# A change to a kernel

A Trainium2 kernel in raw Bass. Each change is traced through the code before it is run; then its result is given, and at the end why.

## The inputs

From the reference program:

~~~python
D_MODEL = 1024
BATCH = 1
SEQ = 512
DEPTH = 1
GRID_W = 64
CTX_LEN = 256
EPS = 1e-6
N_MOD = 6
HG_HEADS = 8
HG_DK = 128
HG_DV = 128
HG_WIDTH = HG_HEADS * HG_DK
HG_CHUNK = 32
CONV_WIDTH = D_MODEL
CONV_K = 3
N_HEADS = 16
N_KV_HEADS = 4
HEAD_DIM = 64
GQA_GROUP = N_HEADS // N_KV_HEADS
ATTN_WIDTH = N_HEADS * HEAD_DIM
KV_WIDTH = N_KV_HEADS * HEAD_DIM
Q_BLOCK = 128
ROPE_THETA = 10000.0
ATTN_SCALE = HEAD_DIM ** -0.5
N_BRANCHES = 3
IN_SPLITS = (HG_WIDTH,) * 5 + (CONV_WIDTH,) * 3 + (ATTN_WIDTH, KV_WIDTH, KV_WIDTH) + (D_MODEL,) * N_BRANCHES
IN_WIDTH = 5 * HG_WIDTH + 3 * CONV_WIDTH + ATTN_WIDTH + 2 * KV_WIDTH + N_BRANCHES * D_MODEL
N_EXPERTS = 16
EXPERT_FF = 1024
CAPACITY_FACTOR = 2
DEPTH_2 = 2
N_MIXERS = 2
N_LAYERS_A = (DEPTH_2 + 1) // 2
N_LAYERS_B = DEPTH_2 // 2
MLA_HEADS = 8
QK_NOPE = 128
QK_ROPE = 64
V_DIM = 128
Q_LORA = 384
KV_LORA = 256
SWA_HEADS = 16
SWA_KV_HEADS = 4
SWA_HEAD_DIM = 64
WINDOW = 128
D_FF = 4 * D_MODEL
BLOCK_Q = 128
def setup_inputs(seed=0):
    out = dict(first_inputs(seed))
    for name, value in second_inputs(seed + 1).items():
        if name != "x":
            out[name + "_2"] = value
    return out
def setup_inputs(seed=0):
    import zlib
    import numpy as np
    out = dict(_drawn_inputs(seed))
    spreads = {}
    factors = {'ctx': 6.885,
     'c_ctx': 2.835,
     'norm2_g': 2.966,
     'hg_norm_g': 4.711,
     'q_norm_g': 8.0,
     'k_norm_g': 8.0,
     'g_mix_2': 6.463,
     'mla_g_q_2': 8.0,
     'mla_g_kv_2': 8.0,
     'swa_b_qkv_2': 8.0,
     'swa_sinks_2': 145.909,
     'swa_b_o_2': 31.294}
    for name, (base, spread) in spreads.items():
        noise = np.random.default_rng([zlib.crc32(name.encode()), seed]).standard_normal(out[name].shape)
        drawn = base * np.exp(spread * noise) if base else spread * noise
        out[name] = jnp.asarray(drawn.astype(out[name].dtype))
    for name, factor in factors.items():
        out[name] = (out[name] * factor).astype(out[name].dtype)
    return out
~~~

## The kernel

This version passes the check below. Parts that the changes do not touch are left out, as marked.

~~~python
import numpy as np
import concourse.bass as bass
from concourse import mybir
from contextlib import ExitStack
P = 128
D = 1024
KT = D // P
T = 512
TC = 256
TA = T + TC
NT, NC_, NA = T // P, TC // P, TA // P
HG = 8
# ... lines 13 to 16 left out
LEVELS = (64, 32, 16, 8, 4, 2, 1)
# ... lines 18 to 22 left out
QT, KVT = QL // P, KVL // P
# ... lines 24 to 39 left out
V_GF, V_GQ, V_GKV, V_BQKV, V_BO, V_QN, V_KN = 256, 264, 267, 269, 281, 289, 290
N_VEC = 384
# ... lines 42 to 79 left out
    where, turn, before, last, count = [], [], [], {}, {}
# ... lines 81 to 114 left out
G_SQKV = G_MV + 8
G_FIN = G_SQKV + 12
def build(nc, stream, vecs, cst, hcst, acst, iota, x, ctxt, router, pos, sinks, bv, out):
# ... lines 118 to 120 left out
    with ctx:
# ... lines 122 to 126 left out
        xT = sb("xT", [P, KT, T])
        hT = sb("hT", [P, KT, T])
        C = sb("C", [P, N_CST])
        V = sb("V", [P, N_VEC])
# ... lines 131 to 135 left out
        rstd = sb("rstd", [P, T])
# ... lines 137 to 140 left out
        PS = ctx.enter_context(nc.psum_tensor("PS", [P, 8, 512], fp32))
        def area(at, *shape):
            n = int(np.prod(shape))
            assert at + n <= arena_n, (at + n, arena_n)
            v = arena[:, at:at + n]
            names = "abcd"[:len(shape)]
            if len(shape) == 1:
                return v
            return v.rearrange(f"p ({' '.join(names)}) -> p {' '.join(names)}",
                               **{k: s for k, s in zip(names[1:], shape[1:])})
# ... lines 151 to 159 left out
        ident = C[:, C_ID:C_ID + P]
        ones = C[:, C_ONE:C_ONE + P]
# ... lines 162 to 165 left out
        mm_done = sem("mm_done")
        evac_done = sem("evac_done")
# ... lines 168 to 171 left out
        n_x, n_ac, n_sq, n_ss, n_r, n_h, n_mod = (sem(n) for n in ("n_x", "n_ac", "n_sq", "n_ss", "n_r", "n_h", "n_mod"))
# ... lines 173 to 197 left out
        def bank_wait(pe, g, first_free=2):
            if isinstance(g, int) and g < 2:
                return
            pe.wait_ge(evac_done, g - 1)
        def gemm(pe, g, gp, su, per, tiles, rhs, kt=KT, ncol=T, units=None, cols=512, waits=True, ready=None):
            kpu = UNIT // cols
            for n, c0 in enumerate(tiles):
                bank = (gp + n) % 2
                bank_wait(pe, g + n)
# ... lines 207 to 214 left out
        def gemm_tok(pe, g, gp, su, tok, toks, c0, ncol, kt=KT, cols=512):
            kpu = UNIT // cols
            bank = gp % 2
            bank_wait(pe, g)
# ... lines 219 to 224 left out
        def evac(act, g, gp, dst, n=T, func=ACT.Copy, w=None, **kw):
            act.wait_ge(mm_done, g + 1)
            src = PS[:, gp % 2, 0:n]
            if w is not None:
                src = src.rearrange("p (a b) -> p a b", b=w)
            nc.scalar.activation(dst, src, func, **kw).then_inc(evac_done, 1)
        def norm_pe(pe, use, sq, kt=KT, n=T):
            for k in range(kt):
                pe.wait_ge(n_sq, NSQ[use] + k + 1)
                mm(PS[:, 7, 0:n], ones, sq[:, k, 0:n], k == 0, k == kt - 1, n_ss if k == kt - 1 else None)
        def norm_act(act, use, src, sq, kt=KT, n=T, ready=None):
            if ready is not None:
                act.wait_ge(*ready)
            for k in range(kt):
                nc.scalar.activation(sq[:, k, 0:n], src[:, k, 0:n], ACT.Square).then_inc(n_sq, 1)
            act.wait_ge(n_ss, NSS[use] + 1)
            if use > 0:
                act.wait_ge(n_h, NH[use])
# ... lines 243 to 245 left out
            nc.scalar.activation(rstd[:, 0:n], rstd[:, 0:n], ACT.Exp, scale=-0.5).then_inc(n_r, 1)
        def norm_dve(v, use, src, dst, g=None, kt=KT, n=T):
            v.wait_ge(n_r, NR[use + 1])
            v.drain()
            for k in range(kt):
                if g is None:
                    nc.vector.tensor_tensor(dst[:, k, 0:n], src[:, k, 0:n], rstd[:, 0:n], ALU.mult)\
                        .then_inc(n_h, 1)
                else:
                    nc.vector.scalar_tensor_tensor(dst[:, k, 0:n], src[:, k, 0:n], g(k), rstd[:, 0:n],
                                                   ALU.mult, ALU.mult).then_inc(n_h, 1)
        def norm_shift(act, use, dst, row, sh, n=T):
            for k in range(KT):
                act.wait_ge(n_h, NH[use] + k + 1)
                nc.scalar.activation(dst[:, k, 0:n], dst[:, k, 0:n], ACT.Identity,
                                     scale=gsc[:, row, k:k + 1], bias=sh[:, k:k + 1]).then_inc(n_mod, 1)
        CORNERS = ((0, 0), (1, 1), (0, 1), (1, 0))
        def squares_early(act, use, part, flip, corner):
            x_, h_ = halves_of(xT, 4 * part, flip), halves_of(hT, 4 * part, flip)
            for i, c in enumerate(CORNERS):
                if i:
                    act.wait_ge(n_x, NX[use] + 3 * part + i)
                else:
                    act.wait_ge(*corner)
                nc.scalar.activation(h_[c], x_[c], ACT.Square).then_inc(n_sq, 1)
        def first_sums(v, use, flip):
            h_ = halves_of(hT, 0, flip)
            v.wait_ge(n_sq, NSQ[use] + 4)
            nc.vector.tensor_tensor(h_[0, 1], h_[0, 1], h_[1, 1], ALU.add)
            nc.vector.tensor_tensor(h_[0, 0], h_[0, 0], h_[1, 0], ALU.add)
        def later_sum(v, use, flip, c):
            a, b = halves_of(hT, 0, flip)[0, c], halves_of(hT, 4, flip)[c, c]
            v.drain()
            v.wait_ge(n_sq, NSQ[use] + 5 + c)
            nc.vector.tensor_tensor(a, a, b, ALU.add).then_inc(n_ac, 1)
        def sums_early(pe, use, flip):
            a, b = halves_of(hT, 0, flip), halves_of(hT, 4, flip)
            for n, c in enumerate((1, 0)):
                pe.wait_ge(n_ac, NAC[use] + 2 - n)
                for i in range(2):
                    mm(PS[:, 2 + n, 0:HN], ones, a[0, c][:, i, :], i == 0, False)
                pe.wait_ge(n_sq, NSQ[use] + 7 + n)
                for i in range(2):
                    mm(PS[:, 2 + n, 0:HN], ones, b[1 - c, c][:, i, :], False, i == 1, n_ss if i else None)
        def scales_early(act, use, flip):
            for n, c in enumerate((1, 0)):
                r = rstd[:, HN * (c ^ flip):HN * (c ^ flip) + HN]
                if n == 0:
                    act.wait_ge(n_h, NH[use])
                    act.drain()
                act.wait_ge(n_ss, NSS[use] + n + 1)
                nc.scalar.activation(r, PS[:, 2 + n, 0:HN], ACT.Ln, bias=epsb, scale=1.0 / D)
                act.drain()
                nc.scalar.activation(r, r, ACT.Exp, scale=-0.5).then_inc(n_r, 1)
        def norm_halves(v, use):
            low, high = slice(0, HN), slice(HN, T)
            for n, cols in enumerate((high, low)):
                v.wait_ge(n_r, NR[use] + n + 1)
                v.drain()
                for k in range(KH):
                    nc.vector.tensor_tensor(hT[:, k, cols], xT[:, k, cols], rstd[:, cols], ALU.mult).then_inc(n_h, 1)
            for cols in (low, high):
                nc.vector.tensor_tensor(hT[:, KH:KT, cols], xT[:, KH:KT, cols],
                                        rstd[:, cols].unsqueeze(1).broadcast_to([P, KH, HN]), ALU.mult)\
                    .then_inc(n_h, 1)
        def shift_halves(act, use, row, sh):
            low, high = slice(0, HN), slice(HN, T)
            for n, (k0, cols) in enumerate(((0, high), (0, low), (KH, low), (KH, high))):
                for i in range(KH):
                    k = k0 + i
                    act.wait_ge(n_h, NH[use] + (KH * n + i + 1 if n < 2 else 2 * KH + n - 1))
                    nc.scalar.activation(hT[:, k, cols], hT[:, k, cols], ACT.Identity,
                                         scale=gsc[:, row, k:k + 1], bias=sh[:, k:k + 1]).then_inc(n_mod, 1)
        def ahead(*counts):
            return [sum(counts[:i]) for i in range(len(counts) + 1)]
        KTS = (KT, KT, KT, 0, KT, KVT, QT, KT, KT, KT, KT)
        NSQ = ahead(*KTS)
        NH = ahead(KT, KT, KT, 0, KT, KVT, QT, 10, KT, 10, 2 * KT)
        NSS = ahead(1, 1, 2, 0, 1, 1, 1, 2, 2, 2, 2)
        NR = ahead(1, 1, 2, 0, 2, 1, 1, 2, 2, 2, 2)
        NX = ahead(0, 0, 6, 0, 0, 0, 0, 6, 6, 6, 6)
        NAC = ahead(1, 0, 2, 0, 2, 0, 0, 2, 2, 2, 2)
        NM_ALL = ahead(KT, KT, KT, 0, KT, 0, 0, 2 * KT, KT, 2 * KT, 0)
        NM = {use: NM_ALL[use] for use in (0, 1, 2, 4, 7, 8, 9)}
        epsb = st8[:, 31:32]
        HN = T // 2
        KH = KT // 2
# ... lines 333 to 381 left out
        def start_pe(pe):
# ... lines 383 to 388 left out
            for k in range(KT):
                g = G_X + k
                bank_wait(pe, g)
# ... lines 392 to 394 left out
                ins.then_inc(mm_done, 1)
            pe.wait_ge(cs_ok, 2)
            first(pe, ada_sel)
            def select(c):
                pe.wait_ge(evac_done, chunk_turn(c) + 1)
# ... lines 400 to 404 left out
            def chunk(c):
                g = chunk_turn(c)
                pe.wait_ge(evac_done, chunk_turn(c - 2) + 1 if c >= 2 else G_X + KT + c - 1)
# ... lines 408 to 418 left out
            pe.wait_ge(n_ac, 1)
# ... lines 420 to 423 left out
            for k in range(KT):
                if k >= 2:
                    pe.wait_ge(evac_done, G_CTX + k - 1)
# ... lines 427 to 429 left out
                ins.then_inc(mm_done, 1)
# ... lines 431 to 435 left out
        def chunk_evac(act, c):
            act.wait_ge(mm_done, chunk_turn(c) + 1)
            act.wait_ge(ada_sel, c)
            nc.scalar.activation(arow[:, c % 2, :], PS[:, c % 2, :], ACT.Copy).then_inc(evac_done, 1)
        def squares_act(act, use, src, sq, n=T):
            for k in range(KT):
                nc.scalar.activation(sq[:, k, 0:n], src[:, k, 0:n], ACT.Square).then_inc(n_sq, 1)
        def scale_act(act, use, n=T):
            act.wait_ge(n_ss, use + 1)
            if use > 0:
                act.wait_ge(n_h, NH[use])
# ... lines 447 to 449 left out
            nc.scalar.activation(rstd[:, 0:n], rstd[:, 0:n], ACT.Exp, scale=-0.5).then_inc(n_r, 1)
        def start_act(act):
            act.wait_ge(vec_t, 3)
            nc.scalar.activation(V[:, :], PS[:, 6, 0:N_VEC], ACT.Copy).then_inc(vec_ok, 1)
# ... lines 454 to 469 left out
            for k in range(KT):
                act.wait_ge(mm_done, G_CTX + k + 1)
                nc.scalar.activation(cT[:, k, :], PS[:, 2 + k % 2, 0:TC], ACT.Copy).then_inc(evac_done, 1)
# ... lines 473 to 480 left out
        def start_dve(v):
# ... lines 482 to 485 left out
            for k in range(1, KT):
                v.wait_ge(n_sq, k + 1)
                v.drain()
                ins = nc.vector.tensor_tensor(hT[:, 0, :], hT[:, 0, :], hT[:, k, :], ALU.add)
            ins.then_inc(n_ac, 1)
# ... lines 491 to 499 left out
        def halves_of(x, j, flip=0):
            return {(r, c): x[:, j + 2 * r:j + 2 * r + 2, HN * (c ^ flip):HN * (c ^ flip) + HN]
                    for r in range(2) for c in range(2)}
# ... lines 503 to 594 left out
        def corner_act(act, n, func=ACT.Copy):
            act.wait_ge(p_p, 7 * n + 5)
            nc.scalar.activation(quad_out(n)[0][:, :, 0:HN], part_bank(0), func).then_inc(p_c, 1)
        def turned_sums(v, ready):
            B = halves(hT)
            v.wait_ge(w_pair[2], 1)
            v.wait_ge(n_mod, ready + KH)
# ... lines 602 to 646 left out
        def ends_dve(v, n):
# ... lines 648 to 651 left out
            nc.vector.tensor_tensor(low[:, :, HN:T], part_u(n, 1), part_bank(1), ALU.add).then_inc(p_d, 1)
            v.wait_ge(p_p, 7 * n + 7)
            nc.vector.tensor_tensor(high[:, :, 0:HN], part_u(n, 1), part_bank(2), ALU.add).then_inc(p_d, 1)
# ... lines 655 to 756 left out
        def square_sum(pe, h):
            pe.wait_ge(h_sq, h + 1)
            nc.tensor.matmul(PS[:, 7, :], ones, hsq, start=True, stop=True).then_inc(h_ss, 1)
# ... lines 760 to 809 left out
        def hgrn_pe(pe):
            first(pe, h_ss)
            pe.wait_ge(n_mod, NM[0] + KH)
# ... lines 813 to 824 left out
        def gate_act(act, h):
# ... lines 826 to 832 left out
            nc.scalar.activation(hsq, hsq, ACT.Ln, bias=1.0).then_inc(h_sl, 1)
            act.wait_ge(h_sm, h + 1)
            nc.scalar.activation(hsq, hsq, ACT.Exp).then_inc(h_sg, 1)
        def prep_act(act, h, d):
# ... lines 837 to 843 left out
            nc.scalar.activation(hL[:, d, :], hL[:, d, :], ACT.Ln, bias=1.0).then_inc(h_l, 1)
# ... lines 845 to 847 left out
        def level_act(act, h, lv):
            act.wait_ge(h_d, NL * h + lv + 1)
            nc.scalar.activation(hW[:, lv % 3, :, :], hW[:, lv % 3, :, :], ACT.Exp).then_inc(h_w, 1)
# ... lines 851 to 854 left out
        def head_act(act, h):
# ... lines 856 to 862 left out
            nc.scalar.activation(hKo[:, 0, :], hKo[:, 0, :], ACT.Exp).then_inc(h_ko, 1)
            level_act(act, h, 2)
            nc.scalar.activation(hKo[:, 1, :], hX[:, KEY_B, :], ACT.Exp).then_inc(h_ko, 1)
            nc.scalar.activation(hQ[:, 1, :], hQ[:, 1, :], ACT.Exp)
            nc.scalar.activation(hT_[:, :, :], hT_[:, :, :], ACT.Exp).then_inc(h_e, 1)
# ... lines 868 to 874 left out
            nc.scalar.activation(hW[:, 1, :, :], hz[:, :, 0:T], ACT.Exp).then_inc(h_k, 1)
# ... lines 876 to 900 left out
            nc.scalar.activation(hr, hr, ACT.Exp, scale=-0.5).then_inc(h_r, 1)
# ... lines 902 to 918 left out
        def decays_dve(v, h, d):
            key, decay = (KEY_F, DECAY_F) if d == 0 else (KEY_B, DECAY_B)
            z, L, X = hz[:, d, :], hL[:, d, :], hX[:, decay, :]
# ... lines 922 to 938 left out
        def factors_dve(v, lv):
            L = LEVELS[lv]
            def half(a, b, side):
# ... lines 942 to 1105 left out
        def item_act(act, s):
            if s < NI:
# ... lines 1108 to 1113 left out
                nc.scalar.activation(r, r, ACT.Exp, scale=-0.5).then_inc(q_r, 1)
# ... lines 1115 to 1127 left out
        def kv_pe(pe, j):
            g, u = G_QKV + j, UNIT_OF["K", 0]
            bank = 2 + j % 2
            if j >= 2:
                pe.wait_ge(evac_done, g - 1)
# ... lines 1133 to 1151 left out
        def kv_act(act, j):
            g = G_QKV + j
            act.wait_ge(mm_done, g + 1)
# ... lines 1155 to 1159 left out
            nc.scalar.activation(dst, src, ACT.Copy).then_inc(evac_done, 1)
# ... lines 1161 to 1262 left out
        def keys_dve(v):
            v.drain()
            half = TA // 2
# ... lines 1266 to 1272 left out
        def swap_halves(pool, gqa_scores):
            for j in range(KT):
# ... lines 1275 to 1277 left out
                elif j == 0:
                    pool.wait_ge(evac_done, G_QKV + 6)
# ... lines 1280 to 1393 left out
        def gqa_score(u, S):
            j, half, e, b = gqa_unit(u)
# ... lines 1396 to 1404 left out
        def gqa_dest(u, c, tb):
            j, half, e, b = gqa_unit(u)
            return (PT[:, (u // 4) % 2, e, 3 * c:3 * c + 3, b * P:(b + 1) * P],
                    tb[:, 0:HK].rearrange("p (a b) -> p a b", b=P))
        def gqa_value(pe, i):
            j, half = i // 2, i % 2
# ... lines 1411 to 1440 left out
        def quad_parts(pe, n, after=None):
# ... lines 1442 to 1457 left out
        def merge_act(act):
            for b in range(3):
                for k in range(2):
# ... lines 1461 to 1471 left out
                    nc.scalar.activation(high[:, :, 0:HN], high[:, :, 0:HN], ACT.Sigmoid).then_inc(g_ok, 1)
# ... lines 1473 to 1558 left out
        def residual_dve(v, n0, gate, tmp, use, ready=None, before_last=None):
            for n in (n0, n0 + 1):
                part = n - n0
                x_ = halves_of(xT, 4 * part)
# ... lines 1563 to 1611 left out
        def copy_x(act, j):
            act.wait_ge(x_turned, j + 1)
            nc.scalar.activation(xT[:, j, :], PS[:, TURN_BANK[j % 4], :], ACT.Copy).then_inc(x_copied, 1)
# ... lines 1615 to 1640 left out
        def turn_h2(pe, i):
            g = G_H2T + i
            bank_wait(pe, g)
            for k in range(4):
                kk = 4 * (i % 2) + k
                ins = nc.tensor.transpose(PS[:, g % 2, k * P:(k + 1) * P],
                                          hT[:, kk, (i // 2) * P:(i // 2 + 1) * P], ident)
            ins.then_inc(mm_done, 1)
# ... lines 1649 to 1651 left out
        def route_pe(pe):
# ... lines 1653 to 1674 left out
            pe.wait_ge(evac_done, G_H2T + 8)
# ... lines 1676 to 1682 left out
        def route_act(act):
# ... lines 1684 to 1687 left out
            nc.scalar.activation(aff[:, :, :], aff[:, :, :], ACT.Exp).then_inc(r_ex, 1)
# ... lines 1689 to 1793 left out
        def experts_pe(pe):
# ... lines 1795 to 1806 left out
            pe.wait_ge(n_ac, NAC[4] + 1)
            mm(PS[:, 3, :], ones, pt[:, 0, :], True, True, n_ss)
        def plain_sums(pe, k0):
            for k in range(k0, k0 + 2):
                pe.wait_ge(n_sq, NSQ[4] + k + 1)
                mm(PS[:, 2, :], ones, hT[:, k, :], k == 0, k == KT - 1)
        def pair_act(act, p, after):
# ... lines 1814 to 1819 left out
            for c in range(2):
# ... lines 1821 to 1823 left out
                nc.scalar.activation(ys[:, c * 512:(c + 1) * 512], PS[:, c, :], ACT.Copy,
                                     scale=wsel[:, bass.ds(p, 1)]).then_inc(e_ys, 1)
# ... lines 1826 to 1853 left out
        def experts_dve(v):
# ... lines 1855 to 1860 left out
            for k in range(KT + 2):
# ... lines 1862 to 1868 left out
                v.wait_ge(n_sq, NSQ[4] + j + 1)
                if j == 0:
                    nc.vector.tensor_scalar(pt[:, 0, :], hT[:, j, :], st8[:, 8:9], None, ALU.mult)
                else:
                    v.drain()
                    ins = nc.vector.scalar_tensor_tensor(pt[:, 0, :], hT[:, j, :], st8[:, 8 + j:9 + j], pt[:, 0, :],
                                                         ALU.mult, ALU.add)
            ins.then_inc(n_ac, 1)
        def final_norm_act(act):
            for k in range(KT):
                act.wait_ge(e_acc, 2 + 8 * (NPAIR - 1) + k + 1)
                nc.scalar.activation(hT[:, k, :], xT[:, k, :], ACT.Square).then_inc(n_sq, 1)
            act.wait_ge(n_ac, NAC[4] + 2)
            act.wait_ge(n_h, NH[4])
            act.drain()
            nc.scalar.activation(rstd[:, :], pt[:, 0, :], ACT.Ln)
            act.drain()
            nc.scalar.activation(rstd[:, :], rstd[:, :], ACT.Exp, scale=-0.5).then_inc(n_r, 1)
            r1 = pt[:, 1, :]
            nc.scalar.activation(r1, PS[:, 2, :], ACT.Ln, bias=epsb, scale=1.0 / D)
            act.drain()
            nc.scalar.activation(r1, r1, ACT.Exp, scale=-0.5).then_inc(n_r, 1)
        def final_norm_dve(v):
            fn = lambda k: V[:, V_FN + k:V_FN + k + 1]
            both = pt[:, 0, :]
            v.wait_ge(n_ss, NSS[4] + 1)
            nc.vector.tensor_scalar(pt[:, 1, :], PS[:, 2, :], EPS / D, EPS * EPS, ALU.mult, ALU.add)
            v.drain()
            nc.vector.scalar_tensor_tensor(both, PS[:, 3, :], 1.0 / D, pt[:, 1, :], ALU.mult, ALU.add).then_inc(n_ac, 1)
            v.wait_ge(n_r, NR[4] + 1)
            v.drain()
            for k in range(KT):
                nc.vector.scalar_tensor_tensor(hT[:, k, :], xT[:, k, :], fn(k), rstd[:, :], ALU.mult, ALU.mult)\
                    .then_inc(n_h, 1)
            v.wait_ge(n_r, NR[4] + 2)
            v.drain()
            for k in range(KT):
                nc.vector.scalar_tensor_tensor(xT[:, k, :], xT[:, k, :], fn(k), pt[:, 1, :], ALU.mult, ALU.mult)
# ... lines 1907 to 1915 left out
        vt = area(14336, NT, D)
# ... lines 1917 to 1926 left out
        def angles_dve(v):
# ... lines 1928 to 1938 left out
            for i, (shift, turn) in enumerate(((np.pi / 2, 0.25), (0.0, 0.0))):
# ... lines 1940 to 1966 left out
        def mla_pe(pe):
            gemm(pe, G_MD, G_MD, U_MD, 0, (0, 128, 256), hT, ready=NM[4])
            norm_pe(pe, 5, sqb, kt=KVT)
            gemm(pe, G_MD + 3, G_MD + 3, U_MD, 0, (384,), hT, waits=False)
            pend[0] += 2
            gemm(pe, G_MD + 4, G_MD + 4, U_MD + 2, 0, (0, 128), hT)
            pend[0] += 2
            pe.wait_ge(n_h, NH[6])
            gemm(pe, G_MK, G_MK, U_MK, 0, range(0, 512, P), ckv, kt=KVT, cols=1024)
            norm_pe(pe, 6, sqb, kt=QT)
            gemm(pe, G_MK + 4, G_MK + 4, U_MK, 0, range(512, D, P), ckv, kt=KVT, cols=1024, waits=False)
            pend[0] += 1
            pe.wait_ge(evac_done, G_MD + 6)
            rotate_pe(pe, 0)
            pe.wait_ge(n_h, NH[7])
            for c in range(3):
                gemm(pe, G_MQ + 4 * c, G_MQ + 4 * c, U_MQ + c, 0, (0, 128, 256, 384), cq, kt=QT)
                pend[0] += 1
                if c:
                    if c == 1:
                        pe.wait_ge(evac_done, G_MQ + 4)
# ... lines 1988 to 1990 left out
            for m in range(NT):
                for c in range(2):
                    g = G_MV + 2 * m + c
                    gemm_tok(pe, g, g, U_MV, ckv, (m * P,), c * 512, 512, kt=KVT, cols=1024)
            pend[0] += 1
            flush(pe)
        def small_squares(act, use, src, kt):
            for k in range(kt):
                nc.scalar.activation(sqb[:, k, :], src[:, k, :], ACT.Square).then_inc(n_sq, 1)
        def small_scale(act, use, kt):
            act.wait_ge(n_ss, NSS[use] + 1)
            act.wait_ge(n_h, NH[use])
            act.drain()
            nc.scalar.activation(rstd[:, :], PS[:, 7, :], ACT.Ln, bias=epsb, scale=1.0 / (kt * P))
            act.drain()
            nc.scalar.activation(rstd[:, :], rstd[:, :], ACT.Exp, scale=-0.5).then_inc(n_r, 1)
        def mla_act(act):
            dst = [ckv[:, 0, :], ckv[:, 1, :], cq[:, 0, :], cq[:, 1, :], cq[:, 2, :], kr]
            take = lambda j: evac(act, G_MD + j, G_MD + j, dst[j])
# ... lines 2010 to 2020 left out
            for j in range(4):
                evac(act, G_MK + j, G_MK + j, kn[:, j, :])
            small_scale(act, 6, QT)
            for j in range(4, 8):
                evac(act, G_MK + j, G_MK + j, kn[:, j, :])
            angles_act(act)
            for j in range(12):
                evac(act, G_MQ + j, G_MQ + j, qr[:, j, :] if j < 4 else qn[:, j - 4, :])
            for j in range(8):
                evac(act, G_MV + j, G_MV + j, vt[:, j // 2, (j % 2) * 512:(j % 2 + 1) * 512])
        def mla_dve(v):
            nc.vector.memset(causal[:, 0:T - P], 0.0)
            nc.vector.tensor_copy(causal[:, T - P:T], C[:, C_CAUS:C_CAUS + P])
            norm_dve(v, 5, ckv, ckv, lambda k: V[:, V_GKV + k:V_GKV + k + 1], kt=KVT)
            norm_dve(v, 6, cq, cq, lambda k: V[:, V_GQ + k:V_GQ + k + 1], kt=QT)
# ... lines 2036 to 2042 left out
        def mla_score(u, S):
            it, qb = u // NT, u % NT
            w = (qb + 1) * P
            q = slice(qb * P, w)
            for c in range(2):
                nc.tensor.matmul(S[:, c, 0:w], qn[:, 2 * it + c, q], kn[:, 2 * it + c, 0:w], start=True, stop=False)
            for c in range(2):
                r = slice(64 * c, 64 * c + 64)
# ... lines 2051 to 2075 left out
        mla_att_pe, mla_att_act, mla_att_dve, mla_out, _ = attention(
            "mla", 16, 2, mla_score, mla_chunk, mla_dest, [list(range(4 * i, 4 * i + 4)) for i in range(4)],
            mla_value, lambda it: [(qn[:, 2 * it + c, :], OB2[c]) for c in range(2)],
            lambda u, h, S: (Pb2[:, u % 2, h, 0:(u % NT + 1) * P], S[:, h, 0:(u % NT + 1) * P]),
            lambda u, h: Pb2[:, u % 2, h, 0:(u % NT + 1) * P], mla_maximum, float((NOPE + ROPE_D) ** -0.5))
        QF = 16
        T_fh = area(0, 2, 4, KH, HN)
        Sw = area(8192, 2, 4, KH, HN)
        Xc = area(16384, 2, 2, 2, HN)
# ... lines 2085 to 2090 stand in the diff
                    (2, 1, 0), (2, 1, 1), (1, 3, 0), (1, 3, 1), (2, 2, 0), (2, 2, 1), (2, 3, 0), (2, 3, 1)]
        N_F1 = sum(1 for f in FF_ORDER if f[0] == 1)
        def bank_of(q, b):
            return PS[:, 4 * (q % 2) + b, :].rearrange("p (a b) -> p a b", a=2)
        def corner_done(q):
            L, n = q // QF, q % QF
            kind = FF_ORDER[n][0]
            before = sum(1 for f in FF_ORDER[:n + 1] if f[0] == kind)
            return (q_ca, N_F1 * L + before) if kind == 1 else (q_cd, (QF - N_F1) * L + before)
        def quad_pe(pe, q, u, X, Tt, top=None, rest=None, late=None):
            A, B = weight_blocks(u), halves(X, 1)
            S = Sw[:, q % 2, :, :, :]
            def product(n, bank, w, x, fresh):
                for i in range(2):
                    for k in range(KH):
                        last = i == 1 and k == KH - 1
                        mm(PS[:, 4 * (q % 2) + bank, i * HN:(i + 1) * HN], w[:, k, i * P:(i + 1) * P], x[:, k, :],
                           fresh and i == 0 and k == 0, last, q_p if last else None, skip_group_check=True)
            unit_wait(pe, u)
            if q >= 2:
                pe.wait_ge(*corner_done(q - 2))
# ... lines 2112 to 2117 left out
            if q >= 2:
                pe.wait_ge(q_d, 4 * (q - 2) + 4)
# ... lines 2120 to 2138 left out
            pe.wait_ge(q_d, 4 * q + 1)
            product(7, 2, A[1, 1], Tt[:, 3, :, :], False)
            pend[0] += 2
        def quad_act(act, q):
            if q >= 2:
                act.wait_ge(q_d, 4 * (q - 2) + 2)
# ... lines 2145 to 2159 left out
        def moving_sums(v, X, Tt, ready=None):
            B = halves(X, 1)
            for i, (t, a, b) in enumerate(((0, B[0, 1], B[0, 0]), (2, B[1, 1], B[0, 1]),
# ... lines 2163 to 2168 left out
        def quad_mid(v, q):
            v.wait_ge(q_x, 2 * q + 2)
            v.wait_ge(q_p, 7 * q + 3)
            nc.vector.tensor_tensor(Uq[:, 0, :, :], Xc[:, q % 2, 1, :, :], bank_of(q, 2), ALU.add).then_inc(q_d, 1)
            v.wait_ge(q_p, 7 * q + 4)
            nc.vector.tensor_tensor(Uq[:, 1, :, :], Xc[:, q % 2, 0, :, :], bank_of(q, 3), ALU.add).then_inc(q_d, 1)
        def ff_pe(pe, L, use):
            for n, (kind, kc, part) in enumerate(FF_ORDER):
                q, u, t0 = QF * L + n, U_FF[L] + 2 * n, 20 * L
                if kind == 1:
                    first_use = n == 0
                    quad_pe(pe, q, u, hT, T_h, (n_mod, NM[use] + KH) if first_use else None,
                            t0 if first_use else None, (n_mod, NM[use] + 2 * KT) if first_use else None)
                else:
# ... lines 2183 to 2189 stand in the diff
                q = QF * L + n
                quad_act(act, q)
                if kind == 1:
                    act.wait_ge(q_p, 7 * q + 5)
                    nc.scalar.activation(fh[:, kc % 2, 4 * part:4 * part + 2, HN:T], bank_of(q, 0), ACT.Relu)\
# ... lines 2195 to 2201 stand in the diff
            c21, c22 = f[:, 2:4, HN:T], f[:, 2:4, 0:HN]
            def square(c):
                return nc.vector.scalar_tensor_tensor(c, c, 0.0, c, ALU.max, ALU.mult)
            nc.vector.tensor_tensor(c22, Uq[:, 1, :, :], Uq[:, 0, :, :], ALU.add)
            v.wait_ge(q_p, 7 * q + 6)
            nc.vector.tensor_tensor(c12, Uq[:, 1, :, :], bank_of(q, 1), ALU.add).then_inc(q_d, 1)
            v.wait_ge(*corner_done(q))
            nc.vector.tensor_tensor(c11, c11, c11, ALU.mult)
            v.drain()
# ... lines 2211 to 2213 left out
            nc.vector.tensor_tensor(c21, Uq[:, 1, :, :], bank_of(q, 2), ALU.add).then_inc(q_d, 1)
# ... lines 2215 to 2219 left out
        def add_to_x(v, L, q, part, use=None):
            def gated(c, r, half, done=None):
                for i in range(2):
                    j = 4 * part + 2 * r + i
                    x_ = xT[:, j, HN * (1 - half):HN * (1 - half) + HN]
                    ins = nc.vector.scalar_tensor_tensor(x_, c[:, i, :], mod2[:, 48 * L + 40 + j:48 * L + 41 + j], x_,
# ... lines 2226 to 2228 left out
            final = None if use is None else n_x
# ... lines 2230 to 2237 left out
            nc.vector.tensor_tensor(Uq[:, 2, :, :], Uq[:, 1, :, :], bank_of(q, 1), ALU.add).then_inc(q_d, 1)
# ... lines 2239 to 2241 left out
                later_sum(v, use, 1, 1)
            v.wait_ge(q_p, 7 * q + 7)
            nc.vector.tensor_tensor(Uq[:, 1, :, :], Uq[:, 1, :, :], bank_of(q, 2), ALU.add).then_inc(q_d, 1)
            v.drain()
            gated(Uq[:, 1, :, :], 1, 0, final)
            v.drain()
        def ff_dve(v, L, use):
            for n, (kind, kc, part) in enumerate(FF_ORDER):
# ... lines 2250 to 2255 stand in the diff
                if n + 1 < QF:
                    weight_sums(v, q + 1, u + 2)
                v.drain()
                if kind == 1:
                    relu_squares(v, L, n, q, kc, part)
                    if part == 1:
                        moving_sums(v, fh[:, kc % 2, :, :], T_fh[:, kc % 2, :, :, :])
                else:
                    add_to_x(v, L, q, part, use + 1 if kc == 3 else None)
# ... lines 2265 to 2271 left out
        def swa_qkv_pe(pe):
            for j in range(12):
                g, su = G_SQKV + j, U_SQKV + 2 * min(j // 4, 2)
                if j < 10:
                    gemm(pe, g, g, su, 0, ((j % 4) * P,), hT, ready=NM[8] if j == 0 else None)
                else:
                    t0 = (j - 10) * 2 * P
                    gemm_tok(pe, g, g, su, hT, (t0, t0 + P), 256, 256)
# ... lines 2280 to 2282 left out
        def swa_qkv_act(act):
            for j in range(12):
                g = G_SQKV + j
                if j < 10:
                    dst = qn[:, j, :] if j < 8 else kl2[:, j - 8, :]
                    evac(act, g, g, dst, func=ACT.Identity, bias=V[:, V_BQKV + j:V_BQKV + j + 1])
                else:
                    evac(act, g, g, VK2[:, 2 * (j - 10):2 * (j - 10) + 2, :], w=256)
        def swa_qkv_dve(v):
# ... lines 2292 to 2294 left out
            v.wait_ge(evac_done, G_SQKV + 10)
# ... lines 2296 to 2299 left out
            nc.vector.tensor_tensor(st8[:, 0:KT], mod2[:, 64:64 + KT], V[:, V_BO:V_BO + KT], ALU.mult)
            v.drain()
            for j in range(KT):
                nc.vector.tensor_scalar(xT[:, j, :], xT[:, j, :], st8[:, j:j + 1], None, ALU.add)
            v.wait_ge(in_swa, 32)
            nc.vector.tensor_scalar(snk[:, 1, :], snk[:, 0, :], -1.0, None, ALU.mult)
            v.wait_ge(evac_done, G_SQKV + 12)
            nc.vector.tensor_tensor(VK2[:, :, :], VK2[:, :, :], bvs.unsqueeze(1).broadcast_to([P, NT, 256]),
# ... lines 2308 to 2316 left out
        def swa_score(u, S):
            g, qb = u // NT, u % NT
            k0, nk = swa_keys(qb)
            for k in range(2):
                for c in range(2):
                    r = slice(64 * c, 64 * c + 64)
# ... lines 2323 to 2346 left out
            for h in range(4):
                nc.vector.tensor_tensor_reduce(s4[:, h, :], s4[:, h, :], BT[:, g, h, (2 - nk) * P:2 * P], 1.0, -3.0e38,
                                               ALU.add, ALU.max, top[:, h:h + 1])
            v.drain()
            nc.vector.scalar_tensor_tensor(neg, top, -0.125, snk[:, 1, 4 * g:4 * g + 4], ALU.mult, ALU.min)
            v.drain()
            return nc.vector.tensor_tensor(extra, neg, snk[:, 0, 4 * g:4 * g + 4], ALU.add)
        swa_att_pe, swa_att_act, swa_att_dve, swa_out, _ = attention(
            "swa", 16, 4, swa_score, swa_chunk, swa_dest, [[u] for u in range(16)], swa_value,
# ... lines 2356 to 2386 stand in the diff
            def load(u, n=UNIT):
                sp.dma_start(ring[slot(u)][:, 0:n], stream[u, :, 0:n]).then_inc(w_loaded[SIGNAL[slot(u)]], 16)
            sp.wait_ge(in_x, 16)
            taken = [0, 0, 0, 0]
            for name, i, place in EARLY:
                u = UNIT_OF[name, i]
                if name == "v":
                    if i:
                        sp.wait_ge(w_vals, i)
                    load(u, UNIT // 2)
                    continue
                if taken[place]:
                    sp.wait_ge(w_pair[place], taken[place])
                taken[place] += 1
                load(u)
                load(u + 1)
            for u in range(U_MERGE, N_UNITS):
                if U_EXP + 10 <= u < U_EXP + WIDE:
                    sp.wait_ge(mm_done, G_H2T + 8)
                elif BEFORE_IN_SLOT[u] is not None:
                    sp.wait_ge(w_used, BEFORE_IN_SLOT[u] + 1 - U_MERGE)
                elif slot(u) < SLOTS:
                    sp.wait_ge(w_pair[slot(u) // 2], taken[slot(u) // 2])
                else:
# ... lines 2411 to 2417 stand in the diff
        def _(pool):
            pool.dma_start(C[:, :], cst).then_inc(in_const, 16)
            pool.dma_start(v_rows, vecs).then_inc(in_vec, 16)
            pool.dma_start(H_CST, hcst).then_inc(in_cst2, 16)
            pool.wait_ge(h_out, HG + 1)
            pool.dma_start(A_CST, acst.rearrange("p (a b) -> p a b", a=2)).then_inc(in_acst, 16)
            swap_halves(pool, gqa_scores)
            pool.wait_ge(p_p, 7 * (N_MERGE + 4))
            pool.wait_ge(b_done, HG)
# ... lines 2427 to 2435 left out
        def _(pe):
# ... lines 2437 to 2440 left out
            pe.wait_ge(evac_done, G_QKV + 6)
# ... lines 2442 to 2450 left out
            pe.wait_ge(evac_done, G_SQKV)
# ... lines 2452 to 2461 left out
        def _(act):
# ... lines 2463 to 2472 left out
            norm_shift(act, 2, hT, 2, mod[:, 24:32])
# ... lines 2474 to 2477 left out
            norm_shift(act, 4, hT, 3, mod2[:, 0:8])
# ... lines 2479 to 2483 left out
            norm_shift(act, 8, hT, 4, mod2[:, 48:56])
# ... lines 2485 to 2491 left out
        def _(v):
# ... lines 2493 to 2499 left out
            norm_dve(v, 2, xT, hT)
# ... lines 2501 to 2513 left out
            norm_dve(v, 8, xT, hT)
# ... lines 2515 to 2519 left out
            residual_dve(v, N_SWO, lambda j: mod2[:, 64 + j:65 + j], Vq, 9,
                         before_last=lambda: weight_sums(v, QF, U_FF[1]))
# ... lines 2522 to 2524 left out
def _units(w, cols, row0=0, kt=KT, width=512):
    w = w[row0:row0 + kt * P][:, cols]
# ... lines 2527 to 2532 left out
def _chunks(w, row0=0, kt=KT, width=512):
    return [_units(w, slice(c, c + width), row0, kt, width) for c in range(0, w.shape[1], width)]
def _stream(a):
# ... lines 2536 to 2538 left out
    q0 = 8 * D
    ada = _chunks(a["ada_w"][0])
    ada2 = _chunks(a["w_ada_2"][0]) + _chunks(a["w_ada_2"][1]) + ada[ADA0:]
    tile = lambda s, h: r(s * D + h * P, P)
    conv = [tile(s, h) for h in range(HG) for s in (5, 6, 7)]
    parts = []
    for name, i, _ in EARLY:
# ... lines 2546 to 2555 left out
        elif name == "K":
            parts.append(_units(w_in, r(q0 + D, 512)))
        else:
            parts.append(_units(w_in, cat(conv[4 * i:4 * i + 4])))
    g0 = q0 + D + 512
    for b, w in enumerate((a["w_proj_a"][0], a["w_proj_b"][0], a["w_proj_c"][0])):
        parts += [_units(w_in, r(g0 + b * D + n * 512, 512)) for n in range(2)]
# ... lines 2563 to 2575 left out
    parts += _chunks(cat([dkv[:, :KVL], a["mla_w_dq_2"][0], kr, kr, np.zeros((D, 256), kr.dtype)], 1))
# ... lines 2577 to 2582 left out
    for layer in range(2):
# ... lines 2584 to 2586 left out
        f2 = [[_units(a["w_ff2_2"][layer], r(n * 512, 512), row0=k * D) for n in range(2)] for k in range(4)]
# ... lines 2588 to 2603 left out
def _constants():
# ... lines 2605 to 2624 left out
    for lv, L in enumerate(LEVELS):
        same = s // (2 * L) == t // (2 * L)
        if lv:
            h[:, (lv - 1) * P:lv * P] = same & ((s % (2 * L) < L) != (t % (2 * L) < L))
# ... lines 2629 to 2661 left out
~~~

## The check

Each version is built for the chip and then run in the instruction-level simulator with its race detector on. The run must end, and the outputs must be finite and agree with the reference within bounds. A version can fail by a data race, a semaphore race, a deadlock, NaN or inf, wrong values, a read of memory that it has not written, or a refusal by the build. The simulator fills memory that was never written with NaN and refuses most reads of bytes that still belong to an earlier tile. The race detector takes semaphore waits and drains, with what follows from them, as order. Queue order serves between TensorE's matmuls and transposes, except in the row-tile case below; on another engine it does not order a compute instruction's write after an earlier compute instruction's read, whatever the distance. It also counts as data races, when nothing orders them, two engines on one PSUM bank and 32-partition quadrant, reads included; two matmuls from different row tiles of one tiling mode into one bank and quadrant; and two Pool instructions in which different Q7 cores both read or both write the same 16 partitions, the cores being counted from each operand's start partition. A wait on an engine's compute instruction covers its earlier compute instructions. Most reads of SBUF or PSUM bytes last written under another tensor's name are refused, padding included.

## Change 1, to the kernel above

~~~diff
--- before.py
+++ after.py
@@ -2085,6 +2085,7 @@
         Uq = area(18432, 3, 2, HN)
         T_h = area(20480, 4, KH, HN)
         fh = area(24576, 2, KT, T)
+        DG = area(20480, KT, P)
         q_p, q_x, q_d, q_ca, q_cd, q_s, q_t = (sem(n) for n in ("q_p", "q_x", "q_d", "q_ca", "q_cd", "q_s", "q_t"))
         f_sq = sem("f_sq")
         FF_ORDER = [(1, 0, 0), (1, 0, 1), (1, 1, 0), (1, 1, 1), (2, 0, 0), (2, 0, 1), (1, 2, 0), (1, 2, 1),
@@ -2183,7 +2184,8 @@
                     fresh = part == 0
                     quad_pe(pe, q, u, fh[:, kc % 2, :, :], T_fh[:, kc % 2, :, :, :],
                             (f_sq, 4 * L + kc + 1) if fresh else None, t0 + 4 + 4 * kc if fresh else None)
-            sums_early(pe, use + 1, 1)
+            if L == 0:
+                sums_early(pe, use + 1, 1)
             flush(pe)
         def ff_act(act, L, use):
             for n, (kind, kc, part) in enumerate(FF_ORDER):
@@ -2195,7 +2197,8 @@
                         .then_inc(q_ca, 1)
                 elif kc == 3:
                     squares_early(act, use + 1, part, 1, corner_done(q))
-            scales_early(act, use + 1, 1)
+            if L == 0:
+                scales_early(act, use + 1, 1)
         def relu_squares(v, L, n, q, kc, part):
             f = fh[:, kc % 2, 4 * part:4 * part + 4, :]
             c11, c12 = f[:, 0:2, HN:T], f[:, 0:2, 0:HN]
@@ -2250,6 +2253,10 @@
                 q, u = QF * L + n, U_FF[L] + 2 * n
                 if n == 0:
                     moving_sums(v, hT, T_h, NM[use])
+                if L == 1 and n == QF - 2:
+                    nc.vector.tensor_tensor(DG, ident.unsqueeze(1).broadcast_to([P, KT, P]),
+                                            V[:, V_GF:V_GF + KT].unsqueeze(2).broadcast_to([P, KT, P]), ALU.mult)\
+                        .then_inc(n_h, 1)
                 if n == QF - 1:
                     first_sums(v, use + 1, 1)
                 quad_mid(v, q)
@@ -2356,31 +2363,68 @@
             lambda u: [(qn[:, 2 * (u // NT) + k, :], OB2[k]) for k in range(2)] if u % NT == NT - 1 else [],
             lambda u, h, S: (Pb3[:, u % 2, h, 0:swa_keys(u % NT)[1] * P], four(S, swa_keys(u % NT)[1] * P)[:, h, :]),
             lambda u, h: Pb3[:, u % 2, h, 0:swa_keys(u % NT)[1] * P], swa_maximum, 0.125, sink=True)
-        xf = area(0, KT, T)
         otok = area(4096, NT, D)
         out_done = sem("out_done")
+        END_TILES = ((0, 0), (0, 1), (1, 0), (1, 1), (2, 0), (2, 1), (3, 0), (3, 1))
+        END_BANK = (0, 7, 1, 5, 2, 6, 4, 0)
+        def end_tile(pe, n):
+            m, half = END_TILES[n]
+            for k in range(KH):
+                ins = nc.tensor.matmul(PS[:, END_BANK[n], k * P:(k + 1) * P],
+                                       xT[:, KH * half + k, m * P:(m + 1) * P], DG[:, KH * half + k, :],
+                                       start=True, stop=True, skip_group_check=True)
+            ins.then_inc(mm_done, 1)
+        def end_sums(pe, n, c):
+            a, b = halves_of(hT, 0, 1)[0, c], halves_of(hT, 4, 1)[1 - c, c]
+            pe.wait_ge(n_ac, NAC[10] + 2 - n)
+            pe.wait_ge(n_sq, NSQ[10] + 7 + n)
+            for t in range(2):
+                for i, x_ in enumerate((a[:, 0, :], a[:, 1, :], b[:, 0, :], b[:, 1, :])):
+                    ins = nc.tensor.matmul(PS[:, 3, 2 * n + t:2 * n + t + 1], x_[:, t * P:(t + 1) * P], ones[:, 0:1],
+                                           start=i == 0, stop=i == 3, skip_group_check=True)
+            ins.then_inc(n_ss, 1)
         def end_pe(pe):
-            for i in range(8):
-                g = G_FIN + i
-                pe.wait_ge(n_h, NH[10] + (4, 8, 8, 8, 12, 16, 16, 16)[i])
-                bank_wait(pe, g)
-                for k in range(4):
-                    kk = 4 * (i % 2) + k
-                    ins = nc.tensor.transpose(PS[:, g % 2, k * P:(k + 1) * P],
-                                              xf[:, kk, (i // 2) * P:(i // 2 + 1) * P], ident)
-                ins.then_inc(mm_done, 1)
+            q = 2 * QF - 1
+            end_sums(pe, 0, 1)
+            pe.wait_ge(n_h, NH[10] + 1)
+            pe.wait_ge(n_x, NX[10] + 5)
+            end_tile(pe, 0)
+            pe.wait_ge(q_d, 4 * q + 2)
+            end_tile(pe, 1)
+            end_tile(pe, 2)
+            pe.wait_ge(q_d, 4 * q + 3)
+            end_tile(pe, 3)
+            end_sums(pe, 1, 0)
+            end_tile(pe, 4)
+            pe.wait_ge(n_x, NX[10] + 6)
+            pe.wait_ge(q_d, 4 * q + 4)
+            end_tile(pe, 5)
+            pe.wait_ge(*corner_done(q))
+            end_tile(pe, 6)
+            pe.wait_ge(evac_done, G_FIN + 1)
+            end_tile(pe, 7)
+        def end_scale(act, n):
+            r = rstd[:, 2 * n:2 * n + 2]
+            act.wait_ge(n_ss, NSS[10] + n + 1)
+            nc.scalar.activation(r, PS[:, 3, 2 * n:2 * n + 2], ACT.Ln, bias=epsb, scale=1.0 / D)
+            act.drain()
+            nc.scalar.activation(r, r, ACT.Exp, scale=-0.5).then_inc(n_r, 1)
+            act.drain()
         def end_act(act):
-            for i in range(8):
-                g = G_FIN + i
-                evac(act, g, g, otok[:, i // 2, (i % 2) * 512:(i % 2 + 1) * 512])
+            act.wait_ge(n_h, NH[10])
+            act.drain()
+            for m in range(NT):
+                if m % 2 == 0:
+                    end_scale(act, m // 2)
+                act.wait_ge(mm_done, G_FIN + 2 * m + 1)
+                nc.scalar.activation(otok[:, m, 0:512], PS[:, END_BANK[2 * m], :], ACT.Identity,
+                                     scale=rstd[:, m:m + 1]).then_inc(evac_done, 1)
         def end_dve(v):
-            for n in range(2):
-                cols = slice(HN * n, HN * n + HN)
-                v.wait_ge(n_r, NR[10] + n + 1)
-                v.drain()
-                for k in range(KT):
-                    nc.vector.scalar_tensor_tensor(xf[:, k, cols], xT[:, k, cols], V[:, V_GF + k:V_GF + k + 1],
-                                                   rstd[:, cols], ALU.mult, ALU.mult).then_inc(n_h, 1)
+            for m in range(NT):
+                v.wait_ge(n_r, NR[10] + m // 2 + 1)
+                v.wait_ge(mm_done, G_FIN + 2 * m + 2)
+                nc.vector.tensor_scalar(otok[:, m, 512:1024], PS[:, END_BANK[2 * m + 1], :], rstd[:, m:m + 1], None,
+                                        ALU.mult).then_inc(n_h, 1)
         block = ctx.enter_context(nc.Block())
         @block.sync
         def _(sp):
@@ -2411,7 +2455,8 @@
                     sp.wait_ge(x_ok, 1)
                 load(u)
             for m in range(NT):
-                sp.wait_ge(evac_done, G_FIN + 2 * m + 2)
+                sp.wait_ge(evac_done, G_FIN + m + 1)
+                sp.wait_ge(n_h, NH[10] + 2 + m)
                 sp.dma_start(out[m * P:(m + 1) * P, :], otok[:, m, :]).then_inc(out_done, 16)
             sp.wait_ge(out_done, 16 * NT)
         @block.gpsimd
~~~

### Trace

1. The hunks in order.
 - `DG = area(20480, KT, P)`: a new view, arena floats 20480 to 21503, inside `T_h = area(20480, 4, KH, HN)` (20480 to 24575).
 - `ff_pe`, `ff_act`: `sums_early` and `scales_early` only for L == 0.
 - `ff_dve`: at L == 1, n == 14, one `tensor_tensor` writes DG and increments n_h.
 - `xf` removed. New `END_BANK`, `end_tile`, `end_sums`, `end_scale`. `end_act` and `end_dve` share the evacuations: ACT takes the left half with evac_done, DVE the right half with n_h.
 - Sync queue: output waits become evac_done >= G_FIN+m+1 and n_h >= NH[10]+2+m.

2. DG against T_h. T_h is read by PE only for kind 1 quads, through `quad_pe(pe, q, u, hT, T_h, ...)`. FF_ORDER has its last kind 1 entries at positions 10 and 11: (1,0,0),(1,0,1),(1,1,0),(1,1,1),(2,0,0),(2,0,1),(1,2,0),(1,2,1),(2,1,0),(2,1,1),(1,3,0),(1,3,1),(2,2,0)... So n=11 is last, and DG is written at n=14. Does DVE at n=14 follow PE's reads of T_h at n=11? `quad_mid` for q waits q_p >= 7q+4, and relu_squares for n=11 waits q_p 7q+6, with the seventh product before the c21 line, partly left out. At n=12 and 13 `quad_mid` waits q_p >= 7q+3 of later quads, covering all PE products of n=11. PE order closes it. T_fh sits at area 0, not touched. DG overlaps neither fh (24576 up) nor Uq (18432 plus 1536 = 19968).

3. DG operands: ident.unsqueeze(1) broadcast to [P,8,128], and V broadcast over the last dim. Both in SBUF, all starting at partition 0. Product is diag of g per k. `V[:, V_GF..+8]` is 256 to 263, the next constant is 264, so eight columns. Is C's ident intact in the arena sense? C is its own tensor. Good. DG is fp32; the old transpose used ident as fp32, so matmul of fp32 xT by DG is legal.

4. Math: out[t, j] = sum over p xT[p,k,t]·DG[p,k,j] = x[t,kP+j]·g. lhsT = xT slice [128 x 128], rhs DG[:,k,:] [128x128]. Correct as a token-major tile. Half 0 covers k 0..3, columns 0..511; half 1 covers 512..1023. Matmul precision for fp32 equals that of the other fp32 gemms.

5. Sums: a = halves_of(hT,0,1)[0,c], two rows of k, cols HN*(c^1). c=1 gives columns 0..255; c=0 gives 256..511. `first_sums` folds h[1,1] into h[0,1] and h[1,0] into h[0,0], `later_sum(c)` adds halves_of(hT,4)[c,c] to a. Remaining: b=[1-c,c]. In `sums_early` the same four slices are used. So squares over k are a[0],a[1],b[0],b[1]. For n=0, c=1, columns 0..255: t=0,1 gives tokens 0..127, 128..255 into PS[:,3,0:2]; n=1 gives tokens 256..511 into PS[:,3,2:4]. rstd columns 2n..2n+1, so rstd[:, m] for m. Output [128 tokens, 1]: lhsT = x_[:, t*128..], rhs ones column. Value scaled by 1/D. `sums_early`, with scale 1/D in `scales_early`, uses the same constant. Right.

6. start flags in bank 3: each t starts a group with start=True, which clears bits in the whole bank but not data; the groups run one after another, so t=0 finishes before t=1 starts. Fine. END tiles likewise: each k is a single matmul start and stop.

7. Counts. NSS use 10: 2 increments, from `end_sums` one each; matches. NR[10] 2: end_scale one each; matches. NH[10] had 2*KT but only the end; now DG's increment is 1, then 4 from end_dve, NH[10]+1 .. +5. `first_sums(v, use+1, 1)` uses no n_h. When is NH[10] complete? Before DG, n_h from use 9 must be done: NH[9] count 10 by `norm_halves`, on DVE at the start of L=1, so DG's increment yields NH[10]+1. Sync waits NH[10]+2+m: end_dve m=0 brings +2. Good. All n_h here are from DVE, in order.

8. evac_done: before end, count is G_FIN; are there evac_done increments within ff? None printed. ACT increments once per m: G_FIN+1 .. +4. Sync waits G_FIN+m+1. mm_done: G_FIN+1..+8, end_tile n gives +n+1. ACT waits 2m+1 (tile 2m, half 0); DVE 2m+2. Good. `evac_done >= G_FIN+1` means bank 0 tile 0 has been read, before tile 7 into bank 0. Good; tile 7 is END_BANK[7]=0.

9. Bank conflicts, last quad q=31, banks 4..7 with q%2=1, and q=30 banks 0..3. `add_to_x` reads: bank_of(q,0) by ACT corner? For kind 2 corner_done is q_cd, DVE. Banks 0,1,2,3 belong to q=30. Which `later_sum` comes first is partly left out, but `later_sum(v, use, 1, 1)` appears within the last quad and sums_early uses the same waits. q=30's readers: DVE finishes q=30 before q=31's add_to_x. NAC waits: n=0 needs +2, n=1 needs +1, so after +2 both are done. That is a DVE increment inside q=31, later than all DVE reads of q=30's banks. ACT reads of q=30's banks? `quad_act(q)` takes Xc, from lines left out; it feeds q_x, and `quad_mid` waits q_x >= 2q+2, so ACT's reads of q=30 precede DVE's. Good. Bank 0 for tile 0 likewise closed.

10. Banks 7,5,6,4. Tile 1 uses bank 7 (b=3), after q_d >= 4q+2: `quad_mid` second increment, reading bank_of(q,3). Closed for DVE. PE's own q=31 products into bank 7 are earlier on PE. Tile 2 uses bank 1. Tile 3 uses bank 5 (b=1) after q_d 4q+3: the add of bank_of(q,1). Tile 5 uses bank 6 (b=2) after q_d 4q+4: the add of bank 2. Tile 6 uses bank 4 (b=0) after corner_done(q), q_cd. That is the DVE corner read, lines left out, but the release for q+2 waits on the same count. ACT reading of banks by `quad_act` of q=31: Xc work, before q_x, before quad_mid's q_d. Closed.

11. xT reads. Tile 0: m=0 half 0, k 0..3, tokens 0..127; tile 1 half 1, k 4..7, same tokens. add_to_x writes xT by halves with n_x; x_ columns HN*(1-half). Part 1 (final q=31) writes k 4..7; part 0 (q=30 n=14) writes k 0..3. `squares_early` at flip 1 pairs n_x with corners (1,1), (0,1), (1,0): NX+5 covers both low-column corners (tokens 0..255), NX+6 the last high one. The final `gated(..., 1, 0, final)` writes columns 256 up, which agrees. Tiles 0 to 3 read tokens 0..255 after NX+5, tiles 5 and 7 come after NX+6, and tile 4 reads only k 0..3, finished in q=30.

12. hT in `end_sums`: n=0 waits n_sq 7, the (0,1) square, plus n_ac 2; n=1 waits n_sq 8, the (1,0) square. Both operands are written by then. otok (4096 to 8191) overlays T_fh slot 1, last read by PE in q=31, before any mm_done that ACT or DVE waits on. Those reads are covered.

13. Bank 3 again, now between PE and ACT. Can `end_sums(pe, 1, 0)` run while `end_scale(act, 0)` reads? ACT: `act.wait_ge(n_ss, NSS[10] + 1)`, then Ln of `PS[:, 3, 0:2]`. PE: after `end_sums(0)` raises n_ss, it waits for NH[10]+1, NX+5, q_d 4q+2, q_d 4q+3, n_ac +1 and n_sq NSQ+8, then writes `PS[:, 3, 2:4]`.
 - n_h, n_x, q_d and n_ac come from DVE, none of which waits for ACT's Ln.
 - n_sq NSQ+8 comes from ACT, but from the last square in `squares_early`, which stands before `end_act` on the ACT queue. A wait on it covers only earlier instructions, so not the Ln.
 - n_r, raised after the Ln, is awaited only by DVE; PE's first wait that implies the Ln is `evac_done, G_FIN + 1`, before tile 7, too late.
 The columns differ, but bank 3 and all four quadrants are shared. The Trainium skill's PSUM page says that engines on one bank and quadrant collide even at disjoint columns. The old `sums_early` put n=0 and n=1 in banks 2 and 3, so this sharing is new.

14. Reverse pair: `end_scale(1)` waits n_ss +2, after which PE does not touch bank 3. That side is ordered.

15. Deadlock check: PE's waits need only DVE and ACT work that precedes their end parts; tile 7's evac_done needs tile 0 and the first `end_scale`, both available. Sync needs all eight evacuations, which follow. No cycle.

16. Weighing: mathematics, counts and overlays hold. The one fault is the unordered PE write and ACT read of bank 3, present on every schedule as a missing order, with no wait between them. The forecast is that the race detector reports a PSUM bank conflict there.

Verdict before the run: it fails with a data race (chance of passing: 6 in 100).

### Result

The version failed with a data race.

~~~text
PsumBankConflict: PSUM bank conflict (core 0): PE WRITE(PS) and the earlier Activation READ(PS) both use PSUM bank 3, partitions 0-31, and nothing orders them: the earlier instruction is Activation instruction #1219 and engine PE is only synchronized with Activation instructions through #1218.
Prior Instruction I-12954 : ACT Activation wait:S[n_ss]>=14 out=[dt.float32@rstd_set:[[512, 128], [1, 2]]] in=[dt.float32@PS_set+1536:[[4096, 128], [1, 2]], dt.float32@st8_set+31:[[32, 128], [1, 1]], 0.0009765625, 0] func=ActivationFunctionType.Ln 
Current Instruction I-10389 :  PE Matmult wait:S[n_sq]>=69 out=[dt.float32@PS_set+1538:[[4096, 128], [1, 1]]] in=[dt.float32@C_set+128:[[1068, 128], [1, 1]], dt.float32@hT_set+256:[[4096, 128], [1, 128]]] start_tensor_calc=True stop_tensor_calc=False tile_size=(128, 128) tile_position=(0, 0) 
~~~

## Trying a fix

Step 13 found it. PE I-10389, wait n_sq>=69 (NSQ[10]+8), is `end_sums(pe, 1, 0)`; ACT I-12954, wait n_ss>=14 (NSS[10]+1), is the first Ln. PE lacks a wait implying that Ln; all other banks hold tiles, so bank 3 stays.

~~~diff
--- before.py
+++ after.py
@@ -2395,4 +2395,5 @@
             pe.wait_ge(q_d, 4 * q + 3)
             end_tile(pe, 3)
+            pe.wait_ge(n_r, NR[10] + 1)
             end_sums(pe, 1, 0)
             end_tile(pe, 4)
~~~

The first Exp raises n_r to NR[10]+1 after the Ln and a drain, so the new wait orders bank 3. ACT reaches that Exp needing only the first sums and earlier work, so no cycle arises. The second n_r increment follows the second sums, hence the wait. The remaining risk is a hidden fault in the DG overlay, the left-out q_d and n_x counts, or the later tiles; the printed counts agree, so passing is likely. Chance of passing: 86 in 100.

The patched version passed the check.

The pass confirms that the check finds no second fault behind the bank 3 conflict; the patched version was not run on a chip. The patch cures the fault: the second sums now follow the first Ln. The new wait names the Exp, one step later than the read, and holds back the queue behind it, so PE gives up overlapping its second sums and tiles 4 to 6 with that Ln and Exp. Tile 7 already stood behind both through `evac_done, G_FIN + 1`. No other printed place needs it.

## Why change 1 failed

The deciding rule stands in the check and on the Trainium skill's PSUM page: engines are kept apart by bank and quadrant, and different columns do not help. Before the change, `sums_early` wrote `PS[:, 2 + n, 0:HN]` and `scales_early` read the same bank for each n, so the second sums could not meet the first Ln.

By the PSUM page a chip can be harmed too: a TensorE write overlapping a ScalarE read in one bank and quadrant raises `PSUM_COLLISION` and can spoil the read. Whether the two would meet in time is not run.

The trace in hindsight. The forecast was right, and by the cause reported. Step 13 decided it and holds. Steps 2, 9 and 10 rested partly on left-out lines: the product order in `quad_pe`, the reads in `quad_act`, and the reader behind `q_cd`. The patched version keeps the DG and otok overlays, every bank in `END_BANK` and the waits before the tiles, and adds one wait on n_r, so the check accepts those orders as they stand in it.

When two small partial results are packed into different columns of one PSUM bank and quadrant, check that PE's write of the second is ordered before or after the other engine's read of the first, directly or through a third engine; a wait on that engine's earlier instruction does not cover the read.
